# A change to a kernel

A Trainium2 kernel in raw Bass. Each change is traced through the code before it is run; then its result is given, and at the end why.

## The inputs

From the reference program:

~~~python
D_MODEL = 1024
BATCH = 1
SEQ = 256
DEPTH = 1
DEC_BATCH = 8
DEC_SEQ = 8
PAST_LEN = 2048
PAGE_SIZE = 128
D_MIX = D_MODEL
H_A = 4
DK_A = D_MIX // 2 // H_A
DV_A = D_MIX // 2 // H_A
H_B = 4
DV_B = D_MIX // 2 // H_B
DK_B = DV_B // 2
CONV_W = 4
CONV_CH = H_A * (2 * DK_A + DV_A)
CHUNK = 64
N_EXPERTS = 32
TOP_K = 4
D_FF = D_MODEL
SWIGLU_LIMIT = 7.0
SWIGLU_ALPHA = 1.702
MOE_BLOCK = 128
PLE_DIM = 256
EPS = 1e-6
NEG = -1e30
SPLITS = (CONV_CH, H_A * DV_A, H_A, H_A,
          H_B * DK_B, H_B * DK_B, H_B * DV_B, H_B * DV_B, H_B, H_B)
IN_W = sum(SPLITS)
kernel_name = "hymba_gdn_mlstm_moe_ple_step"
~~~

The reference program's inputs, by name, type and shape:

~~~text
x_prompt: float32 [1, 256, 1024]
x_sample: float32 [8, 8, 1024]
p_prompt: float32 [1, 1, 256, 256]
p_sample: float32 [1, 8, 8, 256]
state_conv: float32 [1, 8, 3, 1536]
state_gdn: float32 [1, 8, 4, 128, 128]
state_mlstm_c: float32 [1, 8, 4, 64, 128]
state_mlstm_n: float32 [1, 8, 4, 64]
state_mlstm_m: float32 [1, 8, 4]
norm_attn_g: float32 [1, 1024]
w_in: float32 [1, 1024, 3600]
conv_w: float32 [1, 4, 1536]
gdn_a_log: float32 [1, 4]
gdn_dt_bias: float32 [1, 4]
gdn_norm_g: float32 [1, 128]
mlstm_i_bias: float32 [1, 4]
mlstm_f_bias: float32 [1, 4]
mlstm_norm_g: float32 [1, 512]
w_out: float32 [1, 1024, 1024]
norm_moe_g: float32 [1, 1024]
router_w: float32 [1, 1024, 32]
router_b: float32 [1, 32]
expert_w_gu: float32 [1, 32, 1024, 2048]
expert_b_gu: float32 [1, 32, 2048]
expert_w_down: float32 [1, 32, 1024, 1024]
expert_b_down: float32 [1, 32, 1024]
norm_ple_g: float32 [1, 1024]
ple_gate_w: float32 [1, 1024, 1024]
ple_w: float32 [1, 256, 1024]
final_norm_g: float32 [1024]
~~~

## The kernel

This version passes the check below. Parts that the changes do not touch are left out, as marked.

~~~python
from contextlib import ExitStack
import concourse.bass as bass
from concourse import mybir
F32 = mybir.dt.float32
I32 = mybir.dt.int32
F32R = mybir.dt.float32r
ALU = mybir.AluOpType
ACT = mybir.ActivationFunctionType
AX = mybir.AxisListType.X
P = 128
D = 1024
KD = D // P
FF = 1024
H = 4
DK = 128
# ... lines 16 to 18 left out
NSEQ = 8
LS = 8
TP = 256
NTOK = TP + NSEQ * LS
ROWS = [128, 128, 64]
OFF = [0, 128, 256]
NE = 32
# ... lines 26 to 31 left out
SL = 64
NOV = 24
NB = NE + NOV
SLOTW = 2048
# ... lines 36 to 43 stand in the diff
XC = XCW + NSEQ * XCS
C_Z, C_AB, C_QB, C_VB, C_OB, C_IF = 1536, 2048, 2056, 2568, 3080, 3592
def bc(ap, axis, n):
    v = ap.unsqueeze(axis)
    shape = list(v.shape)
    shape[axis] = n
    return v.to_broadcast(shape)
def build(nc, a, o):
    with ExitStack() as ctx:
        sems = {}
        def sb(name, shape, dt=F32):
            return ctx.enter_context(nc.sbuf_tensor(name, shape, dt))
        def sem(name):
# ... lines 57 to 75 stand in the diff
        upto_s = sb("upto_s", [64, 64])
        before = sb("before", [P, P])
        seg_s = sb("seg_s", [64, 64])
# ... lines 79 to 88 left out
        iota_s = sb("iota_s", [P, SL])
# ... lines 90 to 115 left out
        w16 = sb("w16", [P, KD, 16])
        rw = sb("rw", [P, KD, NE])
        lg = sb("lg", [P, 3, NE])
        posb = sb("posb", [P, 3, NB])
# ... lines 120 to 127 stand in the diff
        def take(n):
            nonlocal at
            at += n
            return ring[:, at - n:at]
        xcf = take(NCH * XC)
        xc = xcf.rearrange("p (c t) -> p c t", c=NCH)
        qkv = take(NCH * NTOK).rearrange("p (c t) -> p c t", c=NCH)
        S = take(NSEQ * H * DK).rearrange("p (s h v) -> p s h v", s=NSEQ, h=H)
# ... lines 136 to 144 left out
        xs = XS[:, :, :].rearrange("p t d -> p (t d)")
# ... lines 146 to 151 left out
        stage = SC[:, 14, :]
        M_DG, M_P, M_S, M_ST, M_KW = B_P1, B_A, B_T, B_W, B_Y
        M_NUM = scf[:, 8 * 512:8 * 512 + H * 129].rearrange("p (h v) -> p h v", h=H)
        e_at = 0
        def etake(n):
            nonlocal e_at
# ... lines 158 to 182 stand in the diff
        pw = scf[:, 0:3 * D].rearrange("p (t d) -> p t d", t=3)
        gsc = [scf[:, 3 * D + 512 * i:3 * D + 512 * (i + 1)] for i in range(2)]
        szf = szo[:, :, :].rearrange("p c t -> p (c t)")
        plw = szf[:, 0:2048].rearrange("p (k n) -> p k n", k=2)
        qmf = qm[:, :, :].rearrange("p c t -> p (c t)")
        pT = qmf[:, 0:2 * NTOK].rearrange("p (k t) -> p k t", k=2)
        ptk = va[:, :, :, :].rearrange("p t h v -> p (t h v)")[:, 0:3 * PLE].rearrange("p (t d) -> p t d", t=3)
        x_in = [a["x_prompt"].rearrange("b t d -> (b t) d"), a["x_sample"].rearrange("b t d -> (b t) d")]
        p_in = [a["p_prompt"].rearrange("o b t d -> (o b t) d"), a["p_sample"].rearrange("o b t d -> (o b t) d")]
        y_out = [o["y_p"].rearrange("b t d -> (b t) d"), o["y_s"].rearrange("b t d -> (b t) d")]
        def tok_dram(pair, t):
            return pair[0][OFF[t]:OFF[t] + P, :] if t < 2 else pair[1]
        w_in = a["w_in"].rearrange("o (k p) n -> p (o k) n", p=P)
        w_out = a["w_out"].rearrange("o (k p) n -> p (o k) n", p=P)
        w_gu = a["expert_w_gu"].rearrange("o e (k p) n -> (o e) p k n", p=P)
# ... lines 198 to 220 stand in the diff
        block = ctx.enter_context(nc.Block())
        @block.sync
        def _(sp):
            for t in range(3):
                sp.dma_start(X[0:ROWS[t], t, :], tok_dram(x_in, t)).then_inc(sem("x_in"), 16)
            rows = [("norm_attn_g", 0, 8), ("norm_moe_g", 8, 8), ("norm_ple_g", 16, 8), ("conv_w", 24, 48),
                    ("gdn_norm_g", 72, 1), ("mlstm_norm_g", 73, 4)]
            for name, r, n in rows:
                src = a[name].rearrange("o w (c p) -> (o w c) p", p=P) if name == "conv_w" else \
                    a[name].rearrange("o (c p) -> (o c) p", p=P)
                sp.dma_start(prow[r:r + n, :], src).then_inc(sem("params_in"), 16)
# ... lines 232 to 237 left out
            for g, (_, c0) in enumerate(GROUPS):
# ... lines 239 to 242 left out
                sp.dma_start(wbuf[g % 2], w_in[:, :, c0:c0 + 512]).then_inc(sem(f"group_in{g % 2}"), 16)
# ... lines 244 to 259 left out
            def store(dst, src):
                nonlocal nout
                nout += 1
                sp.dma_start(dst, src).then_inc(sem("out"), 16)
# ... lines 264 to 278 left out
            for s in range(NSEQ):
                store(o["gdn_s"][0, s].rearrange("h k v -> k h v"), S[:, s, :, :])
                for q in range(2):
# ... lines 282 to 310 stand in the diff
            sp.wait_ge(sem("out"), 16 * nout)
        @block.gpsimd
        def _(pool):
            n = [0]
            def link(ins):
                n[0] += 1
                ins.then_inc(sem("pool_chain"), 1)
                pool.wait_ge(sem("pool_chain"), n[0])
# ... lines 319 to 321 left out
            def fill(ap, v):
                link(nc.gpsimd.memset(ap, v))
# ... lines 324 to 327 left out
            fill(epsc[:, 1:2], float(DK) * EPS)
            fill(mhalf[:], -0.5)
            fill(xc[:, :, 0:CW - 1], 0.0)
            fill(va[:, :, :, DK:DK + 1], 1.0)
            fill(qm[:], 0.0)
            fill(g16[:], 0.0)
            fill(gcb[:], 0.0)
# ... lines 335 to 340 stand in the diff
                sh = list(in_.shape)
                e = mhalf[0:sh[0], :] if len(sh) == 2 else None
# ... lines 343 to 380 left out
            nc.gpsimd.tensor_copy(iota_s[:], iota_i[:]).then_inc(sem("consts2"), 1)
            order = [4, 5, 6, 7, 0, 1, 2, 3]
            pool.wait_ge(sem("xsT"), 6)
            for i, c in enumerate(order):
# ... lines 385 to 387 left out
                nc.gpsimd.tensor_tensor(XS[:, i % 2, 0:NTOK], qkv[:, c, :], qkv[:, c, :], ALU.mult).then_inc(sem("sq"), 1)
# ... lines 389 to 392 left out
            for t in range(3):
                for i in range(2):
                    R = ROWS[t]
                    rsqrt("hms", 2 * t + i + 1, "hrs", ms[0:R, t, 10 + i, :], st[0:R, t, i, :])
            rsqrt("ms", 2, "rs", nst[:, 2, :], nst[:, 1, :])
# ... lines 398 to 419 stand in the diff
        @block.tensor
        def _(pe):
            mm = nc.tensor.matmul
            turn = nc.tensor.transpose
# ... lines 424 to 427 left out
            turn(PB[0][:, 0:77], prow[:, :], ident[0:77, 0:77]).then_inc(sem("pcolT"), 1)
# ... lines 429 to 434 left out
            def turn_x(nth, b0):
                for t in range(3):
                    R = ROWS[t]
                    pe.wait_ge(sem("xs"), 3 * nth + t + 1)
                    for hb in range(2):
# ... lines 440 to 445 left out
                        last.then_inc(sem("xsT"), 1)
# ... lines 447 to 471 left out
            for i in range(8):
# ... lines 473 to 475 left out
                mm(PB[1 + i % 2][:, 0:NTOK], ones[:], XS[:, i % 2, 0:NTOK], start=True, stop=True).then_inc(sem("nrm"), 1)
            pe.wait_ge(sem("cnew"), 1)
            pe.wait_ge(sem("proj_out"), len(PROD))
            for c in range(NCH):
# ... lines 480 to 482 left out
                turn(bank(4, 27, c % 4, P), SC[:, 14, 27 * c:27 * c + 27], ident[:]).then_inc(sem("cnewT"), 1)
# ... lines 484 to 489 left out
            mm(PB[0][:, 64:128], ones[0:64, :], glx[:].rearrange("p s g -> p (s g)"), start=True, stop=True)\
                .then_inc(sem("cum"), 1)
# ... lines 492 to 496 left out
            for t in range(3):
                R, o0 = ROWS[t], OFF[t]
                tk = slice(o0, o0 + R)
                if t > 0:
                    pe.wait_ge(sem("mix"), 2 * t)
# ... lines 502 to 519 left out
                pe.wait_ge(sem("A"), t + 1)
# ... lines 521 to 652 left out
            pe.wait_ge(sem("mix"), 6)
# ... lines 654 to 674 left out
            for t in range(3):
                R = ROWS[t]
                for u in range(t + 1):
                    last = mm(PB[1][0:R, NE * t:NE * t + NE], (before if u == t else ones)[0:ROWS[u], 0:R], t3[0][0:ROWS[u], u, :],
                              start=(u == 0), stop=(u == t))
            for u in range(3):
                last = mm(PB[1][:, 96:96 + NE], ones[0:ROWS[u], :], t3[0][0:ROWS[u], u, :], start=(u == 0), stop=(u == 2))
            last.then_inc(sem("pos_ps"), 1)
            pe.wait_ge(sem("gates"), 1)
            for t in range(3):
# ... lines 685 to 775 stand in the diff
                    last = turn(PB[k][:, OFF[t]:OFF[t] + R], ptk[0:R, t, P * k:P * k + P], ident[0:R, 0:R])
            last.then_inc(sem("pT_ps"), 1)
            pe.wait_ge(sem("pT"), 1)
            for i in range(6):
                t, n = i // 2, i % 2
                R = ROWS[t]
# ... lines 782 to 790 left out
            for i in range(6):
                t, n = i // 2, i % 2
                R = ROWS[t]
                if i >= 2:
                    pe.wait_ge(sem("gate"), i - 1)
# ... lines 796 to 800 left out
        def _(act):
            A = nc.scalar.activation
            n = [0]
            def link(ins):
                n[0] += 1
                ins.then_inc(sem("act_chain"), 1)
                act.wait_ge(sem("act_chain"), n[0])
# ... lines 808 to 816 left out
            A(pcol[:, :], PB[0][:, 0:77], ACT.Copy).then_inc(sem("pcol"), 1)
# ... lines 818 to 822 left out
            A(bgu[:].rearrange("p c e -> p (c e)"), PB[2][:, :], ACT.Copy).then_inc(sem("rows_out"), 1)
# ... lines 824 to 832 left out
            def proj_out(j):
# ... lines 834 to 836 left out
                src = PB[4 + j % 4]
# ... lines 838 to 855 left out
                if name in ("z", "ob"):
                    last.then_inc(sem("szo"), 1)
                    act.wait_ge(sem("szo"), (c if name == "z" else 4 + c) + 1)
                    nc.scalar.nop().then_inc(sem("proj_out"), 1)
                else:
                    last.then_inc(sem("proj_out"), 1)
            def silu(i):
                ch = (4 + i) if i < 4 else (i - 4 if i < 8 else i)
                act.wait_ge(sem("conv"), i + 1)
                src = scf[:, 512 * (i % 2):512 * (i % 2) + XC]
                A(qkv[:, ch, 0:TP], src[:, 0:TP], ACT.Silu)
                A(qkv[:, ch, TP:NTOK].rearrange("p (s x) -> p s x", s=NSEQ),
                  src[:, XCW:XC].rearrange("p (s x) -> p s x", s=NSEQ)[:, :, 0:LS], ACT.Silu).then_inc(sem("silu"), 1)
# ... lines 869 to 872 left out
            for i in range(8):
# ... lines 874 to 877 left out
                A(SC[:, 2 + i % 2, 0:NTOK], PB[1 + i % 2][:, 0:NTOK], ACT.Sqrt, bias=epsc[:, 1:2] if q else epsc[:, 0:1],
                  scale=float(DK) if q else 1.0).then_inc(sem("nrm_out"), 1)
            for c in range(NCH):
# ... lines 881 to 884 left out
                if c % 4 == 3:
                    A(crow[0:27, P * (c - 3):P * (c + 1)], PB[4][0:27, :], ACT.Copy).then_inc(sem("crow"), 4)
            act.wait_ge(sem("exarg"), 1)
            A(ex[:].rearrange("p t g -> p (t g)"), ex[:].rearrange("p t g -> p (t g)"), ACT.Exp).then_inc(sem("expx"), 1)
            act.wait_ge(sem("cum"), 1)
# ... lines 890 to 897 left out
                act.wait_ge(sem("warg"), t + 1)
                A(ms[0:R, t, WL:FT + 1, :], ms[0:R, t, WL:FT + 1, :], ACT.Exp).then_inc(sem("wexp"), 1)
# ... lines 900 to 959 stand in the diff
            for k in range(2):
                last = A(pT[:, k, :], PB[k][:, 0:NTOK], ACT.Copy)
            last.then_inc(sem("pT"), 1)
            for i in range(6):
                t, m = i // 2, i % 2
                act.wait_ge(sem("pw_ps"), i + 1)
                A(pw[0:ROWS[t], t, 512 * m:512 * m + 512], PB[2 + i % 2][0:ROWS[t], :], ACT.Copy).then_inc(sem("pw"), 1)
            for i in range(6):
# ... lines 968 to 971 left out
                A(gsc[i % 2][0:ROWS[t], :], PB[6 + i % 2][0:ROWS[t], :], ACT.Sigmoid).then_inc(sem("gate"), 1)
                if m == 1:
                    act.wait_ge(sem("x3"), i + 1)
                    squares(t, XS[:, t, :]).then_inc(sem("ss"), 1)
        @block.vector
        def _(dve):
            V = nc.vector
            n = [0]
            def link(ins):
                n[0] += 1
                ins.then_inc(sem("dve_chain"), 1)
                dve.wait_ge(sem("dve_chain"), n[0])
            def tell(ins, name, by=1):
                ins.then_inc(sem(name), by)
# ... lines 986 to 991 left out
                    tell(V.tensor_scalar(XS[0:R, t, :], X[0:R, t, :], nst[0:R, 2, t:t + 1], None, ALU.mult), "xs")
            def xT_out(nth, gain, b0):
                for i in range(6):
                    t, hb = i // 2, i % 2
                    R = ROWS[t]
                    dve.wait_ge(sem("xsT"), 6 * nth + i + 1)
                    src = PB[b0 + i % 2][:, :].rearrange("p (k x) -> p k x", k=4)[:, :, 0:R]
# ... lines 999 to 1021 left out
            L = XC - (CW - 1)
            for i in range(12):
# ... lines 1024 to 1028 left out
                for w in range(CW):
                    tap = pcol[:, 24 + 12 * w + ch:25 + 12 * w + ch]
                    if w == 0:
                        ins = V.tensor_scalar(acc, xc[:, ch, 0:L], tap, None, ALU.mult)
                    else:
                        ins = V.scalar_tensor_tensor(acc, xc[:, ch, w:w + L], tap, acc, ALU.mult, ALU.add)
# ... lines 1035 to 1047 left out
            dve.wait_ge(sem("cum"), 1)
# ... lines 1049 to 1058 left out
            V.nop().then_inc(sem("cum_out"), 1)
            dve.wait_ge(sem("qkn"), 8)
            levels = 0
            for t in range(3):
# ... lines 1063 to 1084 left out
                tell(V.tensor_tensor(B_A[0:R, :, 0:R], ps(5, R), bc(beta[0:R, t, :], 2, R), ALU.mult), "A")
# ... lines 1086 to 1138 left out
                tell(V.tensor_tensor(xT[:, 0:4, tk], ps(0, R, P), szo[:, 0:4, tk], ALU.mult), "mix")
# ... lines 1140 to 1159 left out
                ins = V.tensor_copy(m(MNEW), PB[7][0:R, 0:H])
# ... lines 1161 to 1170 left out
                for hh in range(2):
                    ins = V.tensor_tensor(M_KW[0:R, hh::2, 64 * hh:64 * hh + 64],
# ... lines 1173 to 1176 left out
                if t == 2:
# ... lines 1178 to 1182 left out
                    V.nop().then_inc(sem("qCT"), 1)
# ... lines 1184 to 1191 left out
                for q in range(2):
                    dst = M_NUM[0:R, 2 * q:2 * q + 2, :]
                    src = PB[1 + q][0:R, 0:258].rearrange("p (h v) -> p h v", h=2)
                    if t == 0:
                        ins = V.tensor_copy(dst, src)
                    else:
# ... lines 1198 to 1200 left out
                        ins = V.tensor_tensor(dst, dst, src, ALU.add)
# ... lines 1202 to 1215 left out
                else:
                    dve.wait_ge(sem("ft_ps"), 1)
                    for hh in range(2):
                        ins = V.tensor_copy(ftp[64 * hh:64 * hh + 64, :, :],
                                            PB[7][64 * hh:64 * hh + 64, 0:NSEQ * H].rearrange("p (s h) -> p s h", h=H)[:, :, hh::2])
                    link(ins)
                    for q in range(2):
                        if q > 0:
                            dve.wait_ge(sem("dC_ps"), 3)
                        for hh in range(2):
                            ins = V.tensor_tensor(vexp[hh][:, :, :], bc(va[0:R, 2, 2 * q + hh, :], 1, NSEQ), bc(inds[:, :], 2, DK + 1), ALU.mult)
# ... lines 1227 to 1229 left out
                        for nn, (s0, s1) in enumerate([(0, 3), (3, 6), (6, 8)]):
                            ins = V.tensor_tensor(Cs[:, s0:s1, q, :], Cs[:, s0:s1, q, :],
                                                  PB[[5, 6, 0][nn]][:, 0:129 * (s1 - s0)].rearrange("p (s v) -> p s v", v=129), ALU.add)
                        tell(ins, "Cs_done")
# ... lines 1234 to 1240 stand in the diff
                dve.wait_ge(sem("x1_ps"), i + 1)
                dst = X[0:R, t, 512 * m2:512 * m2 + 512]
                tell(V.tensor_tensor(dst, dst, PB[i % 4][0:R, :], ALU.add), "x1")
# ... lines 1244 to 1250 left out
            for t in range(3):
                ins = V.max(top[:, t, :], lg[:, t, :])
# ... lines 1253 to 1260 left out
            for t in range(3):
                ins = V.tensor_tensor_scan(INC[:, t, :], ones[:, 0:NE], EQ[:, t, :], 0.0, ALU.mult, ALU.add)
# ... lines 1263 to 1278 left out
            link(V.memset(posb[64:128, 2, 0:NE], 0.0))
            link(V.tensor_scalar(posb[:, :, 0:NE], posb[:, :, 0:NE], -1.0, None, ALU.add))
            cnt, nov, cum, first = t1[0], t1[1], t1[2], t1[3]
            link(V.tensor_copy(cnt, PB[1][:, 96:96 + NE]))
            link(V.tensor_scalar(nov, cnt, float(SL), None, ALU.is_gt))
            for k in range(2, -(-NTOK // SL)):
# ... lines 1285 to 1292 stand in the diff
            link(V.tensor_reduce(ej, tb[0], AX, ALU.add))
            link(V.tensor_tensor(tb[0], bc(iota_s[:, 0:NE], 1, NOV), bc(ej, 2, NE), ALU.is_equal))
            link(V.tensor_tensor(tb[1], tb[0], bc(first, 1, NOV), ALU.mult))
            link(V.tensor_reduce(fj, tb[1], AX, ALU.add))
            link(V.tensor_tensor(sj, iota_s[:, 0:NOV], fj, ALU.subtract))
            link(V.tensor_scalar(sj, sj, float(SL), float(SL), ALU.mult, ALU.add))
# ... lines 1299 to 1305 left out
            tell(V.tensor_copy(etab[:], etabf[:]), "tables")
            dve.wait_ge(sem("tables"), 1)
            for i in range(6):
                t, m2 = i // 2, i % 2
                R = ROWS[t]
                dve.wait_ge(sem("x1_ps"), 6 + i + 1)
                dst = X[0:R, t, 512 * m2:512 * m2 + 512]
# ... lines 1313 to 1396 stand in the diff
                t, m2 = i // 2, i % 2
                R = ROWS[t]
                dve.wait_ge(sem("gate"), i + 1)
                dve.wait_ge(sem("pw"), i + 1)
                link(V.tensor_tensor(gsc[i % 2][0:R, :], gsc[i % 2][0:R, :], pw[0:R, t, 512 * m2:512 * m2 + 512], ALU.mult))
                dst = X[0:R, t, 512 * m2:512 * m2 + 512]
# ... lines 1403 to 1429 left out
    for name, shape in _OUTS:
# ... lines 1431 to 1434 left out
~~~

## The check

Each version is built for the chip and then run in the instruction-level simulator with its race detector on. The run must end, and the outputs must be finite and agree with the reference within bounds. A version can fail by a data race, a semaphore race, a deadlock, NaN or inf, wrong values, a read of memory that it has not written, or a refusal by the build. The simulator fills memory that was never written with NaN and refuses most reads of bytes that still belong to an earlier tile.

## Change 1, to the kernel above

~~~diff
--- before.py
+++ after.py
@@ -36,8 +36,6 @@
 NGU = 8
 NDN = 4
 NCK = NGU + NDN
-NRAW = 6
-NHI = 4
 NSLOT = 12
 XCW = CW - 1 + TP
 XCS = CW - 1 + LS
@@ -57,19 +55,15 @@
             if name not in sems:
                 sems[name] = ctx.enter_context(nc.semaphore(name))
             return sems[name]
-        def twin(name, shape):
-            with nc.sbuf_tensor(name, shape, F32) as plain:
-                pass
-            return plain, sb(name + "_r", shape, F32R)
-        ring, ring_r = twin("ring", [P, NSLOT * SLOTW])
+        ring = sb("ring", [P, NSLOT * SLOTW])
         X = sb("X", [P, 3, D])
-        XS, XH_r = twin("XS", [P, 3, D])
+        XS = sb("XS", [P, 3, D])
         xT = sb("xT", [P, KD, NTOK])
         szo = sb("szo", [P, 8, NTOK])
         qm = sb("qm", [P, H, NTOK])
         kp = sb("kp", [P, 2, NTOK])
         va = sb("va", [P, 3, H, DK + 1])
-        SC, SC_r = twin("SC", [P, 15, H * P])
+        SC = sb("SC", [P, 15, H * P])
         ident = sb("ident", [P, P])
         ones = sb("ones", [P, P])
         upto = sb("upto", [P, P])
@@ -120,8 +114,8 @@
         gateb = sb("gateb", [P, 3, NB])
         etabf = sb("etabf", [P, NB])
         etab = sb("etab", [P, NB], I32)
-        ntotf = sb("ntotf", [P, 2])
-        ntot = sb("ntot", [P, 2], I32)
+        ntotf = sb("ntotf", [P, 1])
+        ntot = sb("ntot", [P, 1], I32)
         MPREV, MCUM, MT, MNEW, DEN, RDEN, EINT, EMT, WL, FT = range(10)
         PB = [ctx.enter_context(nc.psum_tensor(f"bank{i}", [P, 512], F32)) for i in range(8)]
         at = 0
@@ -158,25 +152,20 @@
             e_at += n
             assert e_at <= 15 * 512
             return scf[:, e_at - n:e_at]
-        scr = SC_r[:, :, :].rearrange("p b x -> p (b x)")
-        etake(3 * SL)
-        SEL_r = scr[:, e_at - 3 * SL:e_at].rearrange("p (t s) -> p t s", t=3)
+        SEL = etake(3 * SL).rearrange("p (t s) -> p t s", t=3)
         SELG = etake(3 * P).rearrange("p (t h s) -> p t h s", t=3, h=2)
-        SELT = etake(NTOK)
-        etake(KD * P)
-        xg_r = scr[:, e_at - KD * P:e_at].rearrange("p (k s) -> p k s", k=KD)
-        etake(KD * P)
-        ag_r = scr[:, e_at - KD * P:e_at].rearrange("p (k h s) -> p k h s", k=KD, h=2)
-        hS = etake(2 * FF)
+        SELT = etake(3 * P)
+        xrow = etake(512)
+        xg = etake(512).rearrange("p (j h s) -> p j h s", j=4, h=2)
+        hS = etake(FF)
         gt = etake(KD * SL).rearrange("p (k s) -> p k s", k=KD)
         ut = etake(KD * SL).rearrange("p (k s) -> p k s", k=KD)
         sg = etake(KD * SL).rearrange("p (k s) -> p k s", k=KD)
         act_t = etake(KD * SL).rearrange("p (k s) -> p k s", k=KD)
+        yS = etake(512)
         gT = etake(NTOK)
-        yS = qm[:, :, :].rearrange("p c t -> p (c t)")[:, 0:D]
+        mgain = qm[:, :, :].rearrange("p c t -> p (c t)")[:, 0:D]
         bdr = xT[:, :, :].rearrange("p c t -> p (c t)")[0:NE, 0:D]
-        XL, XL_r = (x[:, 10 * SLOTW:10 * SLOTW + 3 * D].rearrange("p (t d) -> p t d", t=3) for x in (ring, ring_r))
-        mgain = ring[:, 10 * SLOTW + 3 * D:10 * SLOTW + 4 * D]
         tb = [scf[:, 1024 * i:1024 * i + NOV * NE].rearrange("p (j e) -> p j e", j=NOV) for i in range(4)]
         t3 = [scf[:, 4096 + 128 * i:4096 + 128 * i + 3 * NE].rearrange("p (t e) -> p t e", t=3) for i in range(10)]
         t1 = [scf[:, 6144 + 64 * i:6144 + 64 * i + NE] for i in range(12)]
@@ -198,23 +187,17 @@
         w_dn = a["expert_w_down"].rearrange("o e (k p) n -> (o e) p k n", p=P)
         def slot(c):
             return ring[:, c * SLOTW:(c + 1) * SLOTW]
-        def raw(c):
-            return slot(NHI + c % NRAW)
-        def raw_r(c):
-            return ring_r[:, (NHI + c % NRAW) * SLOTW:(NHI + c % NRAW + 1) * SLOTW]
-        def hi_r(c):
-            return ring_r[:, (c % NHI) * SLOTW:(c % NHI + 1) * SLOTW]
         def load_chunk(eng, e, c):
             if c < NGU:
-                src, dst = w_gu[e, :, c, :], raw(c)
+                src, dst = w_gu[e, :, c, :], slot(c)
             else:
                 k = 2 * (c - NGU)
-                src, dst = w_dn[e, :, k:k + 2, :], raw(c).rearrange("p (k n) -> p k n", k=2)
-            eng.dma_start(dst, src).then_inc(sem(f"w_full{c % NRAW}"), 16)
-        POOL_LO = [2, 5, 8]
-        def lo_count(b, c):
-            mine = POOL_LO if c in POOL_LO else [x for x in range(NCK) if x not in POOL_LO]
-            return sem("lo_pool" if c in POOL_LO else "lo_dve"), len(mine) * b + mine.index(c) + 1
+                src, dst = w_dn[e, :, k:k + 2, :], slot(c).rearrange("p (k n) -> p k n", k=2)
+            eng.dma_start(dst, src).then_inc(sem(f"w_full{c}"), 16)
+        def used(b, c):
+            if type(b) is int and b == 0:
+                return c + 1
+            return NCK * b - NDN + c + 1
         GROUPS = [("k", 512), ("q", 0), ("v", 1024), ("qkb", C_QB), ("vb", C_VB), ("z", C_Z), ("ob", C_OB)]
         NG = len(GROUPS)
         PROD = [(g, c) for g in range(NG) for c in range(3 if GROUPS[g][0] == "vb" else 4)]
@@ -282,29 +265,41 @@
                     store(o["c_s"][0, s, 2 * q:2 * q + 2].rearrange("h k v -> (h k) v"), Cs[:, s, q, 0:DK])
                     store(o["n_s"][0, s, 2 * q:2 * q + 2].rearrange("h (k u) -> (h k) u", u=1), Cs[:, s, q, DK:DK + 1])
             sp.wait_ge(sem("out"), 16 * nout)
+            for c in range(NGU):
+                load_chunk(sp, 0, c)
             sp.wait_ge(sem("x1"), 6)
-            sp.nop().then_inc(sem("ring_free"), 1)
             sp.dma_start(mgain, a["norm_moe_g"].to_broadcast([P, D])).then_inc(sem("mgain_in"), 16)
-            for c in range(NRAW):
+            for c in range(NGU, NCK):
                 load_chunk(sp, 0, c)
             sp.dma_start(plw, a["ple_w"].rearrange("o (k p) n -> p (o k) n", p=P)).then_inc(sem("p_in"), 16)
             for t in range(3):
                 sp.dma_start(ptk[0:ROWS[t], t, :], tok_dram(p_in, t)).then_inc(sem("p_in"), 16)
             sp.wait_ge(sem("lg_ps"), 1)
-            sp.dma_start(bdr, a["expert_b_down"].rearrange("o e n -> (o e) n")).then_inc(sem("bdr_in"), 16)
-            for c in range(NRAW, NCK):
-                sp.wait_ge(sem("w_used"), c - NRAW + 1)
-                load_chunk(sp, 0, c)
+            sp.dma_start(bdr, a["expert_b_down"].rearrange("o e n -> (o e) n")).then_inc(sem("p_in"), 16)
+            for c in range(NGU):
+                sp.wait_ge(sem("w_used"), used(0, c))
+                load_chunk(sp, 1, c)
             sp.wait_ge(sem("tables"), 1)
-            total = sp.value_load(ntot[0:1, 0:1], min_val=NE, max_val=NB - 1)
-            with sp.Fori(1, total) as b:
+            rest = sp.value_load(ntot[0:1, 0:1], min_val=NE - 2, max_val=NB - 3)
+            last_b = rest + 1
+            with sp.Fori(0, rest) as i:
+                b = i + 1
+                e = sp.value_load(etab[0:1, bass.ds(b + 1, 1)], min_val=0, max_val=NE - 1)
+                for c in range(NGU):
+                    sp.wait_ge(sem("w_used"), used(b, c))
+                    load_chunk(sp, e, c)
                 e = sp.value_load(etab[0:1, bass.ds(b, 1)], min_val=0, max_val=NE - 1)
-                for c in range(NCK):
-                    sp.wait_ge(sem("w_used"), NCK * b + (c - NRAW + 1))
+                for c in range(NGU, NCK):
+                    sp.wait_ge(sem("w_used"), used(b, c))
                     load_chunk(sp, e, c)
-            sp.wait_ge(sem("moe_done"), 1)
+            sp.wait_ge(sem("w_used"), used(last_b, 3))
             sp.dma_start(wple, a["ple_gate_w"].rearrange("o (k p) n -> p (o k) n", p=P)).then_inc(sem("last_in"), 16)
+            sp.wait_ge(sem("w_used"), used(last_b, 4))
             sp.dma_start(fgain, a["final_norm_g"].rearrange("(o d) -> o d", o=1).to_broadcast([P, D])).then_inc(sem("last_in"), 16)
+            e = sp.value_load(etab[0:1, bass.ds(last_b, 1)], min_val=0, max_val=NE - 1)
+            for c in range(NGU, NCK):
+                sp.wait_ge(sem("w_used"), used(last_b, c))
+                load_chunk(sp, e, c)
             for t in range(3):
                 sp.wait_ge(sem("y_ready"), t + 1)
                 store(y_out[0][OFF[t]:OFF[t] + P, :] if t < 2 else y_out[1], X[0:ROWS[t], t, :])
@@ -335,6 +330,7 @@
             fill(gto[:], 0.0)
             fill(nst[:], 1.0)
             fill(lg[:], 0.0)
+            fill(XS[64:128, 2, :], 0.0)
             nc.gpsimd.memset(ms[:], 0.0).then_inc(sem("consts1"), 1)
             def rsqrt(ready, count, done, out, in_):
                 pool.wait_ge(sem(ready), count)
@@ -398,22 +394,8 @@
             pool.wait_ge(sem("mgain_in"), 16)
             for t in range(3):
                 R = ROWS[t]
-                pool.wait_ge(sem("xs"), 3 + t + 1)
-                nc.gpsimd.tensor_tensor(XL[0:R, t, :], XS[0:R, t, :], mgain[0:R, :], ALU.mult).then_inc(sem("xgain"), 1)
-            for t in range(3):
-                R = ROWS[t]
-                pool.wait_ge(sem("XH"), t + 1)
-                nc.gpsimd.tensor_tensor(XL_r[0:R, t, :], XL[0:R, t, :], XH_r[0:R, t, :], ALU.subtract).then_inc(sem("XL"), 1)
-            def low(b, c):
-                pool.wait_ge(sem("hi"), NCK * b + c + 1)
-                nc.gpsimd.tensor_tensor(raw_r(c), raw(c), hi_r(c), ALU.subtract).then_inc(sem("lo_pool"), 1)
-            pool.wait_ge(sem("tables"), 1)
-            total = pool.value_load(ntot[0:1, 0:1], min_val=NE, max_val=NB - 1)
-            for c in POOL_LO:
-                low(0, c)
-            with pool.Fori(1, total) as b:
-                for c in POOL_LO:
-                    low(b, c)
+                pool.wait_ge(sem("xsT"), 6 + 2 * t + 2)
+                nc.gpsimd.tensor_tensor(XS[0:R, t, :], XS[0:R, t, :], mgain[0:R, :], ALU.mult).then_inc(sem("XN"), 1)
             rsqrt("ms", 3, "rs", nst[:, 2, :], nst[:, 1, :])
             for t in range(3):
                 rsqrt("ms", 4 + t, "rs", nst[0:ROWS[t], 2, t:t + 1], nst[0:ROWS[t], 1, t:t + 1])
@@ -685,91 +667,100 @@
                 last = turn(PB[2][0:NE, OFF[t]:OFF[t] + ROWS[t]], gateb[0:ROWS[t], t, 0:NE], ident[0:ROWS[t], 0:ROWS[t]])
             last.then_inc(sem("gT_ps"), 1)
             pe.wait_ge(sem("gT"), 1)
-            pe.wait_ge(sem("bdr_in"), 16)
+            pe.wait_ge(sem("p_in"), 80)
             for i in range(6):
                 t, n = i // 2, i % 2
                 if i >= 2:
                     pe.wait_ge(sem("x1"), 6 + i - 1)
                 mm(PB[4 + n][0:ROWS[t], :], gT[0:NE, OFF[t]:OFF[t] + ROWS[t]], bdr[:, 512 * n:512 * n + 512],
                    start=True, stop=True).then_inc(sem("x1_ps"), 1)
-            def gather(b, half):
-                if half == 0:
-                    pe.wait_ge(sem("sel"), b + 1)
-                for k in range(4 * half, 4 * half + 4):
-                    for part, src in enumerate((XH_r, XL_r)):
-                        for t in range(3):
-                            R = ROWS[t]
-                            at0 = P * (k % 4) + SL * part
-                            last = mm(PB[6 + half][:, at0:at0 + SL], src[0:R, t, P * k:P * k + P], SEL_r[0:R, t, :],
-                                      start=(k % 4 == 0 and part == 0 and t == 0), stop=(t == 2), skip_group_check=True)
+            def gather(b):
+                pe.wait_ge(sem("sel"), b + 1)
+                for t in range(3):
+                    for h in range(2):
+                        last = mm(PB[7][SL * h:SL * h + SL, :], SEL[:, t, :], XS[:, t, 512 * h:512 * h + 512],
+                                  start=(t == 0), stop=(t == 2), skip_group_check=True)
+                last.then_inc(sem("xrow_ps"), 1)
+            def turn_rows(b):
+                pe.wait_ge(sem("xrow"), b + 1)
+                for j in range(4):
+                    last = turn(PB[7][:, P * j:P * j + P], xrow[:, P * j:P * j + P], ident[:, :])
                 last.then_inc(sem("xg_ps"), 1)
             def turn_select(b):
-                pe.wait_ge(sem("xg"), 2 * b + 3)
                 pe.wait_ge(sem("selg"), b + 1)
+                pe.wait_ge(sem("up"), b + 1)
                 for t in range(3):
-                    R = ROWS[t]
-                    last = mm(PB[6][:, OFF[t]:OFF[t] + R], SELG[0:R, t, :, :].rearrange("p h s -> p (h s)"), ident[0:R, 0:R],
+                    last = turn(PB[2][:, P * t:P * t + P], SELG[:, t, :, :].rearrange("p h s -> p (h s)"), ident[:, :])
+                last.then_inc(sem("selT_ps"), 1)
+            def scatter(b, t):
+                if t == 0:
+                    pe.wait_ge(sem("selT"), b + 1)
+                    pe.wait_ge(sem("yS"), b + 1)
+                else:
+                    pe.wait_ge(sem("x2"), 6 * b + 2 * t)
+                for h in range(2):
+                    last = mm(PB[5 + h][:, :], SELT[SL * h:SL * h + SL, P * t:P * t + P], yS[SL * h:SL * h + SL, :],
                               start=True, stop=True)
-                last.then_inc(sem("selT_ps"), 1)
-            def scatter(b, i):
-                t, n = i // 2, i % 2
-                if i == 0:
-                    pe.wait_ge(sem("selT"), b + 1)
-                    pe.wait_ge(sem("yS"), 2 * b + 2)
-                if i >= 2:
-                    pe.wait_ge(sem("x2"), 6 * b + i - 1)
-                mm(PB[4 + n][0:ROWS[t], :], SELT[:, OFF[t]:OFF[t] + ROWS[t]], yS[:, 512 * n:512 * n + 512],
-                   start=True, stop=True).then_inc(sem("x2_ps"), 1)
-            def chunk(b, c, last_c, lhs, out):
-                s_, v = lo_count(b, c)
-                pe.wait_ge(sem("hi"), NCK * b + c + 1)
-                rows_ = 1 if c < NGU else 2
-                width = SLOTW // rows_
-                for kk in range(rows_):
-                    for part, w in enumerate((hi_r(c), raw_r(c))):
-                        if part == 1 and kk == 0:
-                            pe.wait_ge(s_, v)
-                        for n in range(width // 512):
-                            first = (c in (0, NGU)) and kk == 0 and part == 0
-                            last = mm(PB[out + n][:, :], lhs(rows_ * (c if c < NGU else c - NGU) + kk),
-                                      w[:, width * kk + 512 * n:width * kk + 512 * n + 512],
-                                      start=first, stop=(c == last_c and kk == rows_ - 1 and part == 1), skip_group_check=True)
+                last.then_inc(sem("x2_ps"), 1)
+            def up_chunk(b, c):
+                pe.wait_ge(sem(f"w_full{c}"), 16 * b + 16)
+                w = slot(c)
+                for j in range(2):
+                    for h in range(2):
+                        last = mm(PB[j][SL * h:SL * h + SL, :], xg[:, c % 4, c // 4, :], w[:, FF * h + 512 * j:FF * h + 512 * j + 512],
+                                  start=(c == 0), stop=(c == NGU - 1), skip_group_check=True)
                 last.then_inc(sem("w_used"), 1)
-            def expert(b, first):
-                pe.wait_ge(sem("xg"), 2 * b + 2)
-                for c in range(NGU):
-                    chunk(b, c, NGU - 1, lambda k: xg_r[:, k, :], 0)
-                    if c >= 2 and not first:
-                        scatter(b - 1, c - 2)
-                gather(b + 1, 0)
-                pe.wait_ge(sem("hS"), 2 * b + 2)
-                for m in range(2 * KD):
-                    out, src = PB[m // 4][:, P * (m % 4):P * (m % 4) + P], hS[:, P * m:P * m + P]
-                    last = turn(out, src, ident[:, :])
-                    if m % 8 == 7:
-                        last.then_inc(sem("hT_ps"), 1)
-                gather(b + 1, 1)
-                if not first:
-                    pe.wait_ge(sem("x2"), 6 * b)
+            def down_chunk(b, c):
+                pe.wait_ge(sem(f"w_full{c}"), 16 * b + 16)
+                w = slot(c)
+                for kk in range(2):
+                    for h in range(2):
+                        last = mm(PB[4][SL * h:SL * h + SL, :], act_t[:, 2 * (c - NGU) + kk, :], w[:, D * kk + 512 * h:D * kk + 512 * h + 512],
+                                  start=(c == NGU and kk == 0), stop=(c == NCK - 1 and kk == 1), skip_group_check=True)
+                last.then_inc(sem("w_used"), 1)
+            def turn_hidden(b):
+                pe.wait_ge(sem("hS"), b + 1)
+                if not (type(b) is int and b == 0):
+                    pe.wait_ge(sem("selT"), b)
+                for m in range(KD):
+                    last = turn(PB[2 + m // 4][:, P * (m % 4):P * (m % 4) + P], hS[:, P * m:P * m + P], ident[:, :])
+                last.then_inc(sem("hT_ps"), 1)
+            def down(b):
                 pe.wait_ge(sem("act"), b + 1)
                 for c in range(NGU, NCK):
-                    chunk(b, c, NCK - 1, lambda k: ag_r[:, k, :, :].rearrange("p h s -> p (h s)"), 4)
-                turn_select(b)
-            pe.wait_ge(sem("XL"), 3)
+                    down_chunk(b, c)
+            def expert(b, age):
+                pe.wait_ge(sem("xg"), b + 1)
+                for c in range(NGU):
+                    up_chunk(b, c)
+                    if age >= 2 and 1 <= c <= 3:
+                        scatter(b - 2, c - 1)
+                    if c == 4:
+                        gather(b + 1)
+                    if c == 6:
+                        turn_rows(b + 1)
+                if age >= 1:
+                    turn_select(b - 1)
+                    down(b - 1)
+                turn_hidden(b)
+            pe.wait_ge(sem("XN"), 3)
             pe.wait_ge(sem("x1"), 12)
-            pe.wait_ge(sem("tables"), 1)
-            total = pe.value_load(ntot[0:1, 0:1], min_val=NE, max_val=NB - 1)
-            gather(0, 0)
-            gather(0, 1)
-            expert(0, True)
-            with pe.Fori(1, total) as b:
-                expert(b, False)
-            last_b = pe.value_load(ntot[0:1, 1:2], min_val=NE - 1, max_val=NB - 2)
-            for i in range(6):
-                scatter(last_b, i)
-            pe.wait_ge(sem("x2"), 6 * total)
-            nc.tensor.nop().then_inc(sem("moe_done"), 1)
-            pe.wait_ge(sem("p_in"), 64)
+            gather(0)
+            turn_rows(0)
+            expert(0, 0)
+            expert(1, 1)
+            rest = pe.value_load(ntot[0:1, 0:1], min_val=NE - 2, max_val=NB - 3)
+            with pe.Fori(0, rest) as i:
+                expert(i + 2, 2)
+            last_b = rest + 1
+            for t in range(3):
+                scatter(rest, t)
+            turn_select(last_b)
+            down(last_b)
+            for t in range(3):
+                scatter(last_b, t)
+            pe.wait_ge(sem("x2"), 6 * last_b + 6)
+            pe.wait_ge(sem("p_in"), 80)
             for t in range(3):
                 R = ROWS[t]
                 for k in range(2):
@@ -900,60 +891,53 @@
             for t in range(3):
                 act.wait_ge(sem("x1"), 2 * t + 2)
                 if t == 0:
-                    act.wait_ge(sem("xs_free"), 1)
+                    act.wait_ge(sem("mix"), 6)
                 squares(t, XS[:, t, :]).then_inc(sem("ss"), 1)
             act.wait_ge(sem("larg"), 1)
             A(t3[1][:, :, :], t3[1][:, :, :], ACT.Exp).then_inc(sem("lexp"), 1)
-            for t in range(3):
-                act.wait_ge(sem("xgain"), t + 1)
-                act.wait_ge(sem("xsT"), 6 + 2 * t + 2)
-                A(XH_r[0:ROWS[t], t, :], XL[0:ROWS[t], t, :], ACT.Copy).then_inc(sem("XH"), 1)
             act.wait_ge(sem("gT_ps"), 1)
             A(gT[0:NE, :], PB[2][0:NE, 0:NTOK], ACT.Copy).then_inc(sem("gT"), 1)
-            def gathered(b, half):
-                act.wait_ge(sem("xg_ps"), 2 * b + half + 1)
-                A(xg_r[:, 4 * half:4 * half + 4, :].rearrange("p k s -> p (k s)"), PB[6 + half][:, :], ACT.Copy).then_inc(sem("xg"), 1)
-            def high(b, c):
-                act.wait_ge(sem(f"w_full{c % NRAW}"), 32 * b + 16 * (c // NRAW) + 16)
-                if not (type(b) is int and b == 0 and c < NHI):
-                    act.wait_ge(sem("w_used"), NCK * b + (c - NHI + 1))
-                A(hi_r(c), raw(c), ACT.Copy).then_inc(sem("hi"), 1)
-            def take_y(b):
-                act.wait_ge(sem("w_used"), NCK * b + NCK)
-                for n in range(2):
-                    A(yS[:, 512 * n:512 * n + 512], PB[4 + n][:, :], ACT.Copy).then_inc(sem("yS"), 1)
+            def take_rows(b):
+                act.wait_ge(sem("xrow_ps"), b + 1)
+                A(xrow, PB[7][:, :], ACT.Copy).then_inc(sem("xrow"), 1)
+            def take_gathered(b):
+                act.wait_ge(sem("xg_ps"), b + 1)
+                A(xg.rearrange("p j h s -> p (j h s)"), PB[7][:, :], ACT.Copy).then_inc(sem("xg"), 1)
+            def take_hidden(b):
+                act.wait_ge(sem("w_used"), used(b, NGU - 1))
+                A(hS[:, 0:512], PB[0][:, :], ACT.Copy)
+                A(hS[:, 512:1024], PB[1][:, :], ACT.Copy).then_inc(sem("hS"), 1)
             def take_select(b):
                 act.wait_ge(sem("selT_ps"), b + 1)
-                A(SELT, PB[6][:, 0:NTOK], ACT.Copy).then_inc(sem("selT"), 1)
-            def expert(b, first):
-                for c in range(NGU):
-                    if c == 3 and not first:
-                        take_select(b - 1)
-                        take_y(b - 1)
-                    high(b, c)
-                act.wait_ge(sem("w_used"), NCK * b + NGU)
-                A(hS[:, 0:512], PB[0][:, :], ACT.Copy)
-                A(hS[:, 512:1024], PB[1][:, :], ACT.Copy).then_inc(sem("hS"), 1)
-                gathered(b + 1, 0)
-                high(b, 8)
+                A(SELT, PB[2][:, 0:3 * P], ACT.Copy).then_inc(sem("selT"), 1)
+            def take_y(b):
+                act.wait_ge(sem("w_used"), used(b + 1, NCK - 1))
+                A(yS, PB[4][:, :], ACT.Copy).then_inc(sem("yS"), 1)
+            def gate(b):
                 act.wait_ge(sem("gt"), b + 1)
                 A(sg, gt, ACT.Sigmoid, scale=ALPHA).then_inc(sem("sig"), 1)
-                high(b, 9)
-                gathered(b + 1, 1)
-                high(b, 10)
-                high(b, 11)
-            act.wait_ge(sem("ring_free"), 1)
-            act.wait_ge(sem("tables"), 1)
-            total = act.value_load(ntot[0:1, 0:1], min_val=NE, max_val=NB - 1)
-            gathered(0, 0)
-            gathered(0, 1)
-            expert(0, True)
-            with act.Fori(1, total) as b:
-                expert(b, False)
-            last_b = act.value_load(ntot[0:1, 1:2], min_val=NE - 1, max_val=NB - 2)
+            def expert(b, age):
+                if age >= 1:
+                    gate(b - 1)
+                take_rows(b + 1)
+                take_hidden(b)
+                take_gathered(b + 1)
+                if age >= 1:
+                    take_select(b - 1)
+                    take_y(b - 1)
+            take_rows(0)
+            take_gathered(0)
+            expert(0, 0)
+            expert(1, 1)
+            rest = act.value_load(ntot[0:1, 0:1], min_val=NE - 2, max_val=NB - 3)
+            with act.Fori(0, rest) as i:
+                expert(i + 2, 2)
+            last_b = rest + 1
+            gate(last_b)
             take_select(last_b)
-            take_y(last_b)
-            act.wait_ge(sem("moe_done"), 1)
+            act.wait_ge(sem("w_used"), NCK * last_b + NCK)
+            A(yS, PB[4][:, :], ACT.Copy).then_inc(sem("yS"), 1)
+            act.wait_ge(sem("x2"), 6 * last_b + 6)
             for t in range(3):
                 squares(t, XS[:, t, :]).then_inc(sem("ss"), 1)
             act.wait_ge(sem("pT_ps"), 1)
@@ -1234,7 +1218,6 @@
                 tell(head_norm(B_WT[0:R, :, :], B_ED, B_O, 1), "hn")
                 dve.wait_ge(sem("mixT_ps"), 2 * t + 2)
                 tell(V.tensor_tensor(xT[:, 4:8, tk], ps(3, R, P), szo[:, 4:8, tk], ALU.mult), "mix")
-            V.nop().then_inc(sem("xs_free"), 1)
             for i in range(6):
                 t, m2 = i // 2, i % 2
                 R = ROWS[t]
@@ -1285,8 +1268,7 @@
                 link(V.scalar_tensor_tensor(nov, cnt, float(SL * k), nov, ALU.is_gt, ALU.add))
             link(V.tensor_tensor_scan(cum, ones[:, 0:NE], nov, 0.0, ALU.mult, ALU.add))
             link(V.tensor_tensor(first, cum, nov, ALU.subtract))
-            V.tensor_scalar(ntotf[:, 0:1], cum[:, NE - 1:NE], float(NE), None, ALU.add)
-            link(V.tensor_scalar(ntotf[:, 1:2], cum[:, NE - 1:NE], float(NE - 1), None, ALU.add))
+            link(V.tensor_scalar(ntotf[:, 0:1], cum[:, NE - 1:NE], float(NE - 2), None, ALU.add))
             V.tensor_copy(ntot[:], ntotf[:])
             ej, fj, sj = scf[:, 7480:7480 + NOV], scf[:, 7510:7510 + NOV], scf[:, 7540:7540 + NOV]
             link(V.tensor_tensor(tb[0], bc(iota_s[:, 0:NOV], 2, NE), bc(cum, 1, NOV), ALU.is_ge))
@@ -1313,84 +1295,68 @@
                 V.tensor_tensor(dst, dst, PB[4 + m2][0:R, :], ALU.add).then_inc(sem("x1"), 1)
             dve.wait_ge(sem("x1"), 12)
             def select(b):
+                if not (type(b) is int and b == 0):
+                    dve.wait_ge(sem("xrow_ps"), b)
                 for t in range(3):
-                    ins = V.tensor_scalar(SEL_r[:, t, :], iota_s[:], posb[:, t, bass.ds(b, 1)], None, ALU.is_equal)
+                    ins = V.tensor_scalar(SEL[:, t, :], iota_s[:], posb[:, t, bass.ds(b, 1)], None, ALU.is_equal)
                 tell(ins, "sel")
             def select_gated(b):
+                if not (type(b) is int and b == 0):
+                    dve.wait_ge(sem("selT_ps"), b)
                 for t in range(3):
                     ins = V.tensor_scalar(SELG[:, t, :, :], bc(iota_s[:], 1, 2), posb[:, t, bass.ds(b, 1)], gateb[:, t, bass.ds(b, 1)],
                                           ALU.is_equal, ALU.mult)
                 tell(ins, "selg")
-            def low(b, c):
-                if c not in POOL_LO:
-                    dve.wait_ge(sem("hi"), NCK * b + c + 1)
-                    V.tensor_tensor(raw_r(c), raw(c), hi_r(c), ALU.subtract).then_inc(sem("lo_dve"), 1)
-            def add_y(b, i):
-                t, m2 = i // 2, i % 2
+            def add_y(b, t):
                 R = ROWS[t]
-                dve.wait_ge(sem("x2_ps"), 6 * b + i + 1)
-                dst = X[0:R, t, 512 * m2:512 * m2 + 512]
-                V.tensor_tensor(dst, dst, PB[4 + m2][0:R, :], ALU.add).then_inc(sem("x2"), 1)
-            def expert(b, first):
+                dve.wait_ge(sem("x2_ps"), 3 * b + t + 1)
+                for h in range(2):
+                    dst = X[0:R, t, 512 * h:512 * h + 512]
+                    V.tensor_tensor(dst, dst, PB[5 + h][0:R, :], ALU.add).then_inc(sem("x2"), 1)
+            def hidden(b):
                 e = dve.value_load(etab[0:1, bass.ds(b, 1)], min_val=0, max_val=NE - 1)
-                low(b, 0)
-                low(b, 1)
-                select(b + 1)
-                for c in range(2, NGU):
-                    low(b, c)
-                    if c >= 4 and not first:
-                        add_y(b - 1, c - 4)
-                select_gated(b)
-                dve.wait_ge(sem("w_used"), NCK * b + NGU)
-                V.tensor_copy(hS[:, 1024:1536], PB[2][:, :])
-                V.tensor_copy(hS[:, 1536:2048], PB[3][:, :]).then_inc(sem("hS"), 1)
-                if not first:
-                    add_y(b - 1, 4)
-                    add_y(b - 1, 5)
-                def half_bank(b0, i, h):
-                    return PB[b0 + i][:, :].rearrange("p (k h s) -> p k h s", k=4, h=2)[:, :, h, :]
-                def biased(out, b0, c0):
+                def biased(out, h, c0):
                     for i in range(2):
-                        ins = V.tensor_tensor(out[:, 4 * i:4 * i + 4, :], half_bank(b0, i, 0),
+                        ins = V.tensor_tensor(out[:, 4 * i:4 * i + 4, :],
+                                              PB[2 + i][:, :].rearrange("p (k h s) -> p k h s", k=4, h=2)[:, :, h, :],
                                               bgu[:, c0 + 4 * i:c0 + 4 * i + 4, bass.ds(e, 1)].to_broadcast([P, 4, SL]), ALU.add)
-                    ins.then_inc(sem("lp"), 1)
-                def plus_rest(out, b0):
-                    for i in range(2):
-                        o4 = out[:, 4 * i:4 * i + 4, :]
-                        ins = V.tensor_tensor(o4, o4, half_bank(b0, i, 1), ALU.add)
-                    ins.then_inc(sem("lp"), 1)
-                dve.wait_ge(sem("hT_ps"), 2 * b + 1)
-                biased(gt, 0, 0)
-                dve.wait_ge(sem("lp"), 8 * b + 1)
-                plus_rest(gt, 0)
-                dve.wait_ge(sem("lp"), 8 * b + 2)
+                    return ins
+                dve.wait_ge(sem("hT_ps"), b + 1)
+                biased(gt, 0, 0).then_inc(sem("lp"), 1)
+                dve.wait_ge(sem("lp"), 5 * b + 1)
                 V.tensor_scalar(gt, gt, LIMIT, None, ALU.min).then_inc(sem("gt"), 1)
-                dve.wait_ge(sem("hT_ps"), 2 * b + 2)
-                biased(ut, 2, 8)
-                dve.wait_ge(sem("lp"), 8 * b + 3)
-                plus_rest(ut, 2)
-                dve.wait_ge(sem("lp"), 8 * b + 4)
+                biased(ut, 1, 8).then_inc(sem("lp"), 1)
+                dve.wait_ge(sem("lp"), 5 * b + 2)
+                V.nop().then_inc(sem("up"), 1)
                 V.tensor_scalar(ut, ut, LIMIT, -LIMIT, ALU.min, ALU.max).then_inc(sem("lp"), 1)
-                dve.wait_ge(sem("lp"), 8 * b + 5)
+                dve.wait_ge(sem("lp"), 5 * b + 3)
                 dve.wait_ge(sem("gt"), b + 1)
                 V.scalar_tensor_tensor(ut, ut, 1.0, gt, ALU.add, ALU.mult).then_inc(sem("lp"), 1)
-                dve.wait_ge(sem("lp"), 8 * b + 6)
+                dve.wait_ge(sem("lp"), 5 * b + 4)
                 dve.wait_ge(sem("sig"), b + 1)
-                V.tensor_tensor(act_t, ut, sg, ALU.mult).then_inc(sem("lp"), 1)
-                dve.wait_ge(sem("lp"), 8 * b + 7)
-                V.tensor_copy(ag_r[:, :, 0, :], act_t).then_inc(sem("lp"), 1)
-                dve.wait_ge(sem("lp"), 8 * b + 8)
-                V.tensor_tensor(ag_r[:, :, 1, :], act_t, ag_r[:, :, 0, :], ALU.subtract).then_inc(sem("act"), 1)
-                for c in range(9, NCK):
-                    low(b, c)
-            total = dve.value_load(ntot[0:1, 0:1], min_val=NE, max_val=NB - 1)
+                V.tensor_tensor(act_t, ut, sg, ALU.mult).then_inc(sem("act"), 1)
+                V.nop().then_inc(sem("lp"), 1)
+            def expert(b, age):
+                select(b + 1)
+                if age >= 1:
+                    hidden(b - 1)
+                    select_gated(b - 1)
+                if age >= 2:
+                    for t in range(3):
+                        add_y(b - 2, t)
             select(0)
-            expert(0, True)
-            with dve.Fori(1, total) as b:
-                expert(b, False)
-            last_b = dve.value_load(ntot[0:1, 1:2], min_val=NE - 1, max_val=NB - 2)
-            for i in range(6):
-                add_y(last_b, i)
+            expert(0, 0)
+            expert(1, 1)
+            rest = dve.value_load(ntot[0:1, 0:1], min_val=NE - 2, max_val=NB - 3)
+            with dve.Fori(0, rest) as i:
+                expert(i + 2, 2)
+            last_b = rest + 1
+            hidden(last_b)
+            select_gated(last_b)
+            for t in range(3):
+                add_y(rest, t)
+            for t in range(3):
+                add_y(last_b, t)
             norm(2)
             xT_out(2, 16, 4)
             for i in range(6):
~~~

### Trace

1. The hunks in order:
   - Constants: NRAW and NHI go.
   - Buffers: the F32R twins go; ring, XS and SC become plain F32; ntotf and ntot shrink to one column.
   - SC carving: SEL, SELG, SELT, xrow, xg, hS, gt, ut, sg, act_t, yS and gT are re-carved; mgain moves into qm.
   - Ring helpers: `slot(c)`, one `w_full{c}` per chunk, and `used(b, c)`.
   - SP: chunks 0 to 7 load before `x1`, 8 to 11 after; bdr counts on `p_in`; the block loop is skewed.
   - Pool: a zero fill of `XS[64:128, 2, :]`; gain is applied in place on XS (`XN`); the low-part subtraction goes.
   - PE: gather to bank 7, up to banks 0 and 1, hidden turns to 2 and 3, down to 4, scatter to 5 and 6, skewed by two blocks.
   - ACT: copies for the new pipeline; `xs_free` becomes `mix` 6.
   - DVE: select, hidden and add_y are skewed; `xs_free` goes.

2. SC space in columns: 192+384+384+512+512+1024+4·512+512+320 = 5888, below 7680. gT lies at 5568 to 5888; t3 ends at 5344 and t1 starts at 6144. No live overlap appears while gT is written. tb overlaps SEL and its neighbours, but `select(0)` follows the table chain on DVE.

3. Gather algebra. `PB[7][SL * h:SL * h + SL, :]` takes rows 64h with K=128. `start=(t == 0)` for h=0 clears quadrants 0 and 1, and for h=1 quadrants 2 and 3; the Trainium skill's PSUM page keeps those independent. Row (h,s) holds x[s, 512h+col]. After the four turns xg[p,j,h,s] = x[s, 512h+128j+p], and chunk c reads `xg[:, c % 4, c // 4, :]`, which is 4h+j = c. Correct. Token tile 2 now contracts over all 128 rows: XS rows 64 to 127 are filled with zero and posb there is -1, so they add nothing.

4. Does gain in place collide with the transposes? Pool waits `xsT` at 6+2t+2; PE raises it twice per t, after reading XS tile t. PE waits `XN` 3 before gathering. mgain in qm is loaded after `x1` 6. Closed.

5. `w_used` order on PE: up(0) is 1 to 8, up(1) 9 to 16, down(0) 17 to 20, up(2) 21 to 28. `used(0,c)` = c+1; `used(1,0)` = 9; `used(1,8)` = 17, the first down chunk of block 0; `used(2,0)` = 21. SP therefore reloads slot 8 for block 1 after down(0) read it. `w_full{c}` at 16b+16 has only one load in flight. At the end rest = total-2 and last_b = total-1: the loop loads up to up(last_b) and down(rest), and the tail loads down(last_b). ACT's final wait 12·last_b+12 equals the final total. `p_in` reaches 16+48+16 = 80, and both waits ask for 80.

6. Does the early load of slots 0 to 7 overwrite live ring data? It follows the wait on all output stores. Where w_out and some carved pieces sit is left out; the printed part shows no conflict.

7. Deadlock, for PE expert(k):
   - scatter(k-2,1) needs add_y(k-2,0), which DVE runs after hidden(k-1) and select_gated(k-1).
   - hidden(k-1) needs turn_hidden(k-1), at the end of PE expert(k-1), and the sigmoid from ACT gate(k-1), the first act of ACT expert(k).
   - select_gated(k-1) needs turn_select(k-2), in PE expert(k-1).
   - select(k+1) needs gather(k), in PE expert(k-1).

   All precede, so there is no cycle.

8. Single buffers:
   - xg is rewritten after `used(b, NGU - 1)`, when every up chunk has read it.
   - hS is rewritten after up(b), which follows turn_hidden(b-1) on PE.
   - Banks 0 and 1 are guarded by `hS`.
   - Bank 2 is guarded by `up` and `selT`, bank 3 by `up`.
   - Bank 4 is guarded by `yS`, waited in scatter before the next down.
   - SELT and yS are rewritten after counts that follow the previous scatter.
   - act_t is rewritten after `hT_ps` b+1, which follows down(b-1).
   - `lp` rises five per block, its nop coming after earlier increments were waited.

9. Banks 5 and 6 remain. PE writes both in each scatter tile; DVE reads both in `add_y`. For t of 1 and 2 the guard is `pe.wait_ge(sem("x2"), 6 * b + 2 * t)`. For t=0 the waits are only `selT` b+1 and `yS` b+1. What frees the banks from add_y(b-1,2)? The old code had `pe.wait_ge(sem("x2"), 6 * b)` in each expert; that wait went with the block.

10. Test by hand at b=1. scatter(0,2) runs in PE expert(2) at c=3, after `x2` ≥ 4. DVE then does add_y(0,2), raising `x2` to 5 and 6. scatter(1,0) runs in PE expert(3) at c=1. The PE waits between them:
   - gather(3): `sel` 4, from select(3), the first item of DVE expert(2).
   - turn_rows(3): `xrow`, from ACT after gather(3).
   - turn_select(1): `selg` 2 and `up` 2, from DVE expert(2) before its add_y(0,·).
   - down(1): `act` 2, from hidden(1), also before add_y(0,·).
   - turn_hidden(2): `hS` 3 from ACT after up(2), and `selT` 2.
   - expert(3): `xg` 4 from ACT expert(2), then `w_full` from SP.
   - scatter(1,0): `selT` 2 and `yS` 2, both from ACT expert(2).

   Every DVE event reached is earlier in DVE order than add_y(0,2).

11. Does a path through ACT or SP see add_y(0,2)? The first DVE signal after it that another engine consumes is from DVE expert(3): `sel` 5, then `gt` 3. ACT's gate(2) belongs to ACT expert(3), after the yS copy that scatter(1,0) waits for. `sel` 5 is consumed by gather(4), at c=4 of PE expert(3), after scatter(1,0). SP waits only on `w_used` here. So nothing orders the DVE read of banks 5 and 6 before the PE write.

12. The same gap recurs for every later block and at the tail, where scatter(last_b,0) does not wait for add_y(rest,2). Down chunks and turns lie between, so timing alone probably keeps values right, but that is not an order. The Trainium skill's PSUM page says that PSUM must be semaphore-guarded by bank and quadrant and that hardware does not arbitrate; full-height tiles share every quadrant.

13. Forecast: shapes, counts, layouts and waits otherwise close. The one open fault is on every schedule: the bank 5 and 6 write in scatter(b,0) is unordered against the read in add_y(b-1,2), first at b=1. A race detector working on order should report it; only one looking solely at overlap in time would let it through.

Verdict before the run: it fails with a data race (chance of passing: 20 in 100).

### Result

The version failed with a data race.

~~~text
PsumBankConflict: PSUM bank conflict (core 0): PE WRITE(bank5) and the earlier DVE READ(bank5) both use PSUM bank 5, partitions 0-31, and nothing orders them: the earlier instruction is DVE instruction #457 and engine PE is only synchronized with DVE instructions through #456.
Prior Instruction I-3621 : DVE TensorTensor wait:S[x2_ps]>=R[DVE_tmp_3618] out=[dt.float32@X_set+2048:[[3072, 64], [1, 512]]] in=[dt.float32@X_set+2048:[[3072, 64], [1, 512]], dt.float32@bank5_set:[[512, 64], [1, 512]]] op=AluOpType.add  update:S[x2]++1
Current Instruction I-1994 :  PE Matmult wait:S[yS]>=R[PE_tmp_1990] out=[dt.float32@bank5_set:[[512, 128], [1, 512]]] in=[dt.float32@SC_set+5056:[[7680, 64], [1, 512]], dt.float32@SC_set+576:[[7680, 64], [1, 128]]] start_tensor_calc=True stop_tensor_calc=True tile_size=(64, 128) tile_position=(0, 0) 
~~~

## Trying a fix

Step 9 found this. The message's bank5 write reads SC columns 576 and 5056, so it is `scatter(b, 0)` with h=0; the 64-row read at `X` column 2048 is `add_y(b - 1, 2)`. Bank 6 is equally exposed. The t=0 path needs `x2` at 6b.

~~~diff
--- before.py
+++ after.py
@@ -697,6 +697,5 @@
                     pe.wait_ge(sem("selT"), b + 1)
                     pe.wait_ge(sem("yS"), b + 1)
-                else:
-                    pe.wait_ge(sem("x2"), 6 * b + 2 * t)
+                pe.wait_ge(sem("x2"), 6 * b + 2 * t)
                 for h in range(2):
                     last = mm(PB[5 + h][:, :], SELT[SL * h:SL * h + SL, P * t:P * t + P], yS[SL * h:SL * h + SL, :],
~~~

At t=0 the wait asks for `x2` at 6b, raised by the last read of bank 6 in `add_y(b - 1, 2)`, so both banks are free, the tail included. For b=0 it asks for zero. DVE reaches that add without needing `scatter(b, 0)`, so no cycle arises; later `x2` increments follow that scatter. The risk left is a second fault hidden by the early stop, perhaps in the tail or left-out lines. Chance of passing: 83 in 100.

The patched version passed the check.

The pass confirms, in the simulator only and not on a chip, that the t=0 wait removes the conflict and lets the skewed loop and tail finish. The patch cures the fault and keeps the skew. The wait asks for slightly more than bank 5 alone needs: the h=0 write to bank 5 needs only 6b-1 adds, while the single wait also covers the last read of bank 6.

## Why change 1 failed

The rule is the PSUM page's in the Trainium skill: accesses by two engines to one bank and quadrant need a semaphore order, because hardware does not arbitrate. Before the change, `pe.wait_ge(sem("x2"), 6 * b)` stood in each expert after the first, ahead of the down chunks that wrote the shared banks. A chip is exposed if the two accesses overlap; whether timing makes them overlap was not run.

The trace in hindsight. Steps 9 to 11 decided it: the missing t=0 wait, then the check of every path by which PE could learn of add_y(0,2). Both hold.

Step 3's "posb there is -1" rests partly on left-out lines: the printed memset and subtraction cover only columns 0 to NE. The zero fill of XS supports the gather independently of posb, provided that no left-out line writes those rows before the gather. Step 6 rested on left-out ring carving. Step 12's "timing alone probably keeps values right" is a guess. Its "full-height tiles share every quadrant" does not fit the reported pair: the read in `add_y(b - 1, 2)` covers 64 partitions, so the two accesses share quadrants 0 and 1 only, which is enough for the conflict. Step 9's "in each expert" is too wide, since the old wait stood under `if not first:`.

The patched version's pass settles, for the simulator only, the doubt on ring reuse and the counts and waits of steps 5, 7 and 8. It shows that posb does no harm there, not that every column of it is -1. The tail case of step 12 is the same fault, and the same edited line covers it.

To carry over. When work that writes PSUM is skewed across blocks and reuses banks, check that the first write of each block, not only the later ones, is ordered after another engine's last read of the same bank and quadrant in the previous block, by its own wait or through a chain of waits. List any bank-release wait that went out with a removed block.
